# A change to a kernel

A Trainium2 kernel in raw Bass. Each change is traced through the code before it is run; then its result is given, and at the end why.

## The inputs

From the reference program:

~~~python
D_MODEL = 2048
BATCH = 1
SEQ = 256
DEPTH = 1
HEAD_DIM = 128
LRU_BLOCKS = 6
LRU_BD = 128
LRU_W = LRU_BLOCKS * LRU_BD
LRU_C = 8.0
CONV_W = 4
SWA_HEADS = 6
SWA_W = SWA_HEADS * HEAD_DIM
DILATED_PATTERNS = ((128, 1), (512, 4), (2048, 16))
SB_HEADS = 4
SB_W = SB_HEADS * HEAD_DIM
MIX_W = LRU_W + SWA_W + SB_W
IN_W = 2 * LRU_W + 3 * SWA_W + 3 * SB_W
Q_BLOCK = 128
REL_BUCKETS = 32
REL_MAX_DIST = 2048
PEER_HEADS = 8
PEER_NKEYS = 128
PEER_EXPERTS = PEER_NKEYS * PEER_NKEYS
PEER_DQ = 256
PEER_TOPK = 16
TOK_BLOCK = 128
NEG_INF = -1e30
EPS = 1e-6
kernel_name = "hybrid_lru_dilated_stickbreak_peer_block"
_drawn_inputs = setup_inputs
def setup_inputs(seed: int = 0) -> dict:
    key = jax.random.key(seed)
    ks = jax.random.split(key, 24)
    D = D_MODEL
    f32 = jnp.float32
    def nrm(k, shape, s):
        return jax.random.normal(k, shape, f32) * s
    u = jax.random.uniform(ks[13], (DEPTH, LRU_W), f32, minval=0.9, maxval=0.999)
    sig = u ** (1.0 / LRU_C)
    lam = jnp.log(sig) - jnp.log1p(-sig)
    return {
        "x": nrm(ks[0], (BATCH, SEQ, D), 1.0),
        "c": nrm(ks[1], (BATCH, D), 1.0),
        "w_mod": nrm(ks[2], (DEPTH, D, 6 * D), 0.5 * D ** -0.5),
        "b_mod": nrm(ks[3], (DEPTH, 6 * D), 0.02),
        "norm_mix": 1.0 + nrm(ks[4], (DEPTH, D), 0.02),
        "norm_ffn": 1.0 + nrm(ks[5], (DEPTH, D), 0.02),
        "w_in": nrm(ks[6], (DEPTH, D, IN_W), D ** -0.5),
        "conv_w": nrm(ks[7], (DEPTH, CONV_W, LRU_W), CONV_W ** -0.5),
        "conv_b": nrm(ks[8], (DEPTH, LRU_W), 0.02),
        "lru_w_rec": nrm(ks[9], (DEPTH, LRU_BLOCKS, LRU_BD, LRU_BD), LRU_BD ** -0.5),
        "lru_b_rec": nrm(ks[10], (DEPTH, LRU_W), 0.02),
        "lru_w_in": nrm(ks[11], (DEPTH, LRU_BLOCKS, LRU_BD, LRU_BD), LRU_BD ** -0.5),
        "lru_b_in": nrm(ks[12], (DEPTH, LRU_W), 0.02),
        "lru_lambda": lam,
        "rel_bias": nrm(ks[14], (REL_BUCKETS, SWA_HEADS), 0.1),
        "gnorm_lru": 1.0 + nrm(ks[15], (DEPTH, LRU_W), 0.02),
        "gnorm_swa": 1.0 + nrm(ks[16], (DEPTH, SWA_W), 0.02),
        "gnorm_sb": 1.0 + nrm(ks[17], (DEPTH, SB_W), 0.02),
        "w_out": nrm(ks[18], (DEPTH, MIX_W, D), MIX_W ** -0.5),
        "peer_wq": nrm(ks[19], (DEPTH, D, PEER_HEADS * PEER_DQ), D ** -0.5),
        "peer_subkeys": nrm(ks[20], (DEPTH, PEER_HEADS, 2, PEER_NKEYS, PEER_DQ // 2), (PEER_DQ // 2) ** -0.5),
        "peer_u": nrm(ks[21], (DEPTH, PEER_EXPERTS, D), D ** -0.5),
        "peer_v": nrm(ks[22], (DEPTH, PEER_EXPERTS, D), 1.0),
        "final_norm": 1.0 + nrm(ks[23], (D,), 0.02),
    }
def setup_inputs(seed=0):
    import zlib
    import numpy as np
    out = dict(_drawn_inputs(seed))
    spreads = {}
    factors = {'norm_mix': 3.73,
     'conv_b': 2.819,
     'lru_b_rec': 31.574,
     'lru_b_in': 24.613,
     'rel_bias': 3.337,
     'gnorm_lru': 96.27,
     'gnorm_swa': 99.625,
     'gnorm_sb': 124.255,
     'final_norm': 23.201,
     'norm_ffn': 18.718}
    for name, (base, spread) in spreads.items():
        noise = np.random.default_rng([zlib.crc32(name.encode()), seed]).standard_normal(out[name].shape)
        drawn = base * np.exp(spread * noise) if base else spread * noise
        out[name] = jnp.asarray(drawn.astype(out[name].dtype))
    for name, factor in factors.items():
        out[name] = (out[name] * factor).astype(out[name].dtype)
    return out
~~~

## The kernel

This version passes the check below. Parts that the changes do not touch are left out, as marked.

~~~python
from contextlib import ExitStack
import concourse.bass as bass
import numpy as np
from concourse import mybir
P = 128
F32 = mybir.dt.float32
F32R = mybir.dt.float32r
I32 = mybir.dt.int32
U32 = mybir.dt.uint32
ALU = mybir.AluOpType
ACT = mybir.ActivationFunctionType
AX = mybir.AxisListType
T = 256
TT = T // P
D = 2048
KD = D // P
EPS = 1e-6
LRU_N, SWA_H, SB_H = 6, 6, 4
CONV_W = 4
LRU_C = 8.0
HEAD_SCALE = 128.0 ** -0.5
PATTERNS = ((128, 1), (512, 4), (2048, 16))
BUCKETS, MAX_DIST = 32, 2048
NEG_INF = -1e30
TAKEN = -3.0e38
PEER_H, TOPK = 8, 16
HC = 2 * PEER_H
NB = 128
XA, QC, KC, VC, QB, KB, VB, GA, NZ = 0, 6, 10, 14, 18, 24, 30, 36, 42
N_OUT = NZ
N_WQ = N_OUT + KD
N_U = N_WQ + KD
W_RING = 4
N_SLAB = KD
M_G1 = 2 * KD
M_S2 = M_G1 + KD
M_C2 = M_S2 + KD
M_G2 = M_C2 + KD
M_ALL = M_G2 + KD
M_RING0 = 6
M_RING = 4
M_MID = 36
GB = 2
FIRST = 12
EARLY = 20
LAG = 24
NV = NB // GB
assert LAG % (4 * GB) == 0
TAILS = LAG // GB // 4
V_TAIL = NV - 4 * TAILS + 2
GT = 4
TQ = 4
TW = T // TQ
SPREADS = T // GT
HOT_RING = 4
PAR = {}
_at = 0
for _name, _n in (("c", KD), ("norm_mix", KD), ("norm_ffn", KD), ("final_norm", KD), ("b_mod", 6 * KD),
                  ("conv_w", CONV_W * LRU_N), ("conv_b", LRU_N), ("b_rec", LRU_N), ("b_in", LRU_N),
                  ("lam", LRU_N), ("gnorm", LRU_N + SWA_H + SB_H)):
    PAR[_name] = (_at, _n)
    _at += _n
N_PAR = _at
CST = {"ident": (0, P), "iota": (P, P)}
N_CST = 2 * P
MIX = {"after": (0, P), "strict": (P, T), "bar": (P + T, T), "times": (P + 2 * T, T)}
N_MIX = P + 3 * T
N_SHIFT = T + P
class Steps:
    def __init__(self, engine, sem):
        self.engine, self.sem, self.n = engine, sem, 0
    def did(self, ins):
        ins.then_inc(self.sem, 1)
        self.n += 1
        return self.n
    def settle(self, n=None):
        self.engine.wait_ge(self.sem, self.n if n is None else n)
def hybrid_block(nc, xT, par, cst, mixc, shifts, relb, wmod, wst, lruw, subk, vtab, rel_dram, gates_dram, res_dram, out):
    ctx = ExitStack()
    with ctx:
        def sem(name):
            return ctx.enter_context(nc.semaphore(name))
        base = (nc.sbuf_base + 31) // 32 * 32
        size = (nc.sbuf_usable_end - base) // 4 - 8
        ctx.enter_context(nc.sbuf_tensor("slab", [P, size], F32))
        def at(name, kb, shape, dt=F32):
            assert kb * 256 + int(np.prod(shape)) <= size, name
            return nc.alloc_sbuf_tensor_at(name, [P, *shape], dt, offset=base + int(kb * 1024))
# ... lines 89 to 97 left out
        wraw = at("wraw", 13.5, [W_RING, KD, P])
        wlo = at("wlo", 13.5, [W_RING, KD, P], F32R)
        hid = at("hid", 45.5, [KD, T])
        h_lo = at("h_lo", 45.5, [KD, T], F32R)
# ... lines 102 to 114 left out
        th = at("th", 115.5, [LRU_N, T])
        vs = at("vs", 121.5, [TT, SWA_H + SB_H, P])
        relbias = at("relbias", 131.5, [SWA_H, T])
        mix_sb = at("mix_sb", 145.5, [N_MIX])
        csil_row = at("csil_row", 149.5, [D])
        mod_ring = [at(f"mod_ring{i}", 157.5 + 8 * i, [D]) for i in range(M_RING)]
        lw = at("lw", 213.5, [2, LRU_N, P])
        zs0, zs1 = at("zs0", 205.5, [SB_H, T]), at("zs1", 209.5, [SB_H, P])
        e0, e1 = at("e0", 137.5, [SB_H, T]), at("e1", 211.5, [SB_H, P])
        sp0, sp1 = at("sp0", 141.5, [SB_H, T]), at("sp1", 189.5, [SB_H, P])
        yc = at("yc", 61.5 + QC, [SB_H, T])
        l1 = at("l1", 97.5, [SWA_H, T])
        l0 = at("l0", 109.5, [SWA_H, P])
        pt0 = at("pt0", 61.5 + QB, [SWA_H, T])
        pt1 = at("pt1", 61.5 + KB, [SWA_H, P])
        squares1 = at("squares1", 97.5, [KD, T])
        sq_ring = at("sq_ring", 61.5, [4, T])
        res = at("res", 189.5, [KD, T])
        h_hi = at("h_hi", 61.5, [KD, T], F32R)
        chi = at("chi", 173.5, [4, KD, P], F32R)
        qry = at("qry", 213.5, [4, T])
        eqs = at("eqs", 205.5, [PEER_H, T])
        k = 77.5
        score = at("score", k, [TT, HC, P]); k += 16
        left = at("left", k, [TT, HC, P]); k += 16
        cand = at("cand", k, [PEER_H, T]); k += 8
        cleft = at("cleft", k, [PEER_H, T]); k += 8
        subk_sb = at("subk_sb", k, [HC, P]); k += 8
        top_v = at("top_v", k, [TT, HC, TOPK]); k += 2
        top_i = at("top_i", k, [TT, HC, TOPK], U32); k += 2
        top_f = at("top_f", k, [TT, HC, TOPK]); k += 2
        best_i = at("best_i", k, [PEER_H, TOPK], I32); k += 0.5
        half_i = at("half_i", k, [PEER_H, TOPK], I32); k += 0.5
        half_f = at("half_f", k, [PEER_H, TOPK]); k += 0.5
        pick_t = at("pick_t", k, [TT, 3, PEER_H, TOPK]); k += 3
        assert k <= 157.5
        gstage = at("gstage", 85.5, [2, NB, TW])
        hot_a = at("hot_a", 173.5, [HOT_RING, GT, P])
        hot_b = at("hot_b", 181.5, [HOT_RING, GT, P])
        whi = at("whi", 77.5, [W_RING, KD, P], F32R)
        vraw = at("vraw", 109.5, [2 * GB, D])
        vlo = at("vlo", 109.5, [2 * GB, D], F32R)
        vhi = [at("vhi01", 141.5, [2, D], F32R)[:, j] for j in range(2)]
        vhi += [at("vhi23", 157.5, [2, D], F32R)[:, j] for j in range(2)]
        yacc = at("yacc", 173.5, [D])
        gring = at("gring", 181.5, [2, TQ, GB, TW])
        praw = at("praw", 185.5, [2, GB, T])
        plo = at("plo", 185.5, [2, GB, T], F32R)
        phi = at("phi", 189.5, [2, GB, T], F32R)
        act_u = at("act_u", 193.5, [LAG, T])
        y0 = at("y0", 141.5, [D])
        res2 = at("res2", 109.5, [KD, T])
        squares3 = at("squares3", 61.5, [KD, T])
        ps = ctx.enter_context(nc.psum_tensor("ps", [P, 8, 512], F32))
        def banks(b, *shape):
            n = int(np.prod(shape))
            flat = ps[:, b:b + (n + 511) // 512, :].rearrange("p a b -> p (a b)")[:, 0:n]
            names = "abcd"[:len(shape)]
            if len(shape) == 1:
                return flat
            return flat.rearrange(f"p ({' '.join(names)}) -> p {' '.join(names)}",
                                  **{names[i]: shape[i] for i in range(1, len(shape))})
        ps_w = [banks(0, T), banks(1, T)]
# ... lines 178 to 191 left out
        def pcol(name, i=0, n=None):
            a, w = PAR[name]
            return par_sb[:, a + i:a + i + (w - i if n is None else n)]
        def mixcol(name, i=0):
            a, w = MIX[name]
            return mix_sb[:, a + i:a + w]
# ... lines 198 to 205 left out
        def mod_tile(m):
            if m < M_G1:
                slot = m % M_RING0
                return (mod_first[:, slot] if slot < 4 else mod_ring[slot - 4][:]), s_m0[slot], (m // M_RING0 + 1) * 16
            slot, turn = m % M_RING, (m - M_G1) // M_RING
            return mod_ring[slot][:], s_m[slot], (turn + 1) * 16
        def tile_of(tensor, i):
            return tensor[:, bass.ds(i, 1)].rearrange("p o t -> p (o t)")
# ... lines 214 to 216 left out
        s_w = [sem(f"w_loaded{i}") for i in range(W_RING)]
# ... lines 218 to 222 left out
        s_dve, s_act = sem("dve_steps"), sem("act_steps")
# ... lines 224 to 230 left out
        s_modacc, s_modv, s_acc = sem("mod_tiles_added"), sem("mod_parts"), sem("slab_banks_done")
        s_wmm, s_wev = sem("chunk_products"), sem("chunks_evacuated")
        s_conv, s_gate, s_sig, s_a = sem("conv_done"), sem("gates_in_psum"), sem("sigmoids"), sem("a_and_tanh")
        s_var, s_sqrt, s_gelu = sem("lru_scale_squared"), sem("lru_scale"), sem("gate_branch_done")
        s_vt, s_vev = sem("v_transposed"), sem("v_evacuated")
        s_sl, s_slr, s_sm, s_se, s_sp = (sem("swa_logits"), sem("swa_logits_read"), sem("swa_shifted"),
                                         sem("swa_exp"), sem("swa_probs"))
        s_spt, s_spe, s_so = sem("swa_probs_transposed"), sem("swa_probsT_ready"), sem("swa_out")
        s_bz, s_bzr, s_bln, s_bsp = sem("sb_scores"), sem("sb_scores_read"), sem("sb_log"), sem("sb_softplus")
        s_baf, s_bx, s_bex, s_bp, s_bo = (sem("sb_after"), sem("sb_exponent"), sem("sb_expd"), sem("sb_weights"),
                                          sem("sb_out"))
        s_ya, s_yb, s_yc, s_y = sem("ya_ready"), sem("yb_ready"), sem("yc_ready"), sem("y_normed")
        s_sqk = sem("x1_tiles_squared")
        s_sc, s_scr = sem("peer_scores"), sem("peer_scores_read")
        s_gx, s_ge, s_pk, s_pkt, s_pkr = (sem("gate_shifted"), sem("gate_exp"), sem("picks_ready"),
                                          sem("picks_transposed"), sem("picks_read"))
        s_hot, s_gmm, s_gev = sem("one_hots"), sem("gates_spread"), sem("gates_staged")
        s_gst = [sem(f"gates_stored{q}") for q in range(TQ)]
        s_hhi, s_h1, s_h2 = sem("h_hi_tiles"), sem("h1_tiles"), sem("h2_tiles")
        s_chi, s_clo = sem("chunk_hi_halves"), sem("chunk_lo_halves")
        s_whi, s_wlo, s_vhi, s_vlo = sem("w_hi_ready"), sem("w_lo_ready"), sem("v_hi_ready"), sem("v_lo_ready")
        s_pm, s_phi, s_plo = sem("weights_ready"), sem("weights_hi_ready"), sem("weights_lo_ready")
        s_y0mm, s_vmm, s_yadd = sem("y0_group_products"), sem("y1_products"), sem("y1_added")
        s_y0e, s_yt, s_x2, s_o, s_st = (sem("y0_evacuated"), sem("y_transposed"), sem("x2_tiles"), sem("out_tiles"),
                                        sem("out_stored"))
        block = ctx.enter_context(nc.Block())
        def stretch(engine, n0, n1, body, per=4):
            if n1 - n0 >= 2 * per:
                assert (n1 - n0) % per == 0
                with engine.Fori(0, (n1 - n0) // per) as i:
                    for j in range(per):
                        body((n0 + j) % per, i * per + (n0 + j), i, n0 + j)
            else:
                for n in range(n0, n1):
                    body(n % per, n, 0, n)
        def turns(i, n, ring, per=4):
            return i * (per // ring) + (n // ring + 1)
        @block.sync
        def _(sp):
# ... lines 270 to 275 left out
            def load_mod(m):
                tile, loaded, _ = mod_tile(m)
                sp.dma_start(tile, wmod[m]).then_inc(loaded, 16)
            def load_w(slot, n):
                sp.dma_start(wraw[:, slot], wst[bass.ds(n, 1)].rearrange("o p k c -> (o p) k c")).then_inc(s_w[slot], 16)
            for kk in range(M_RING0 // 2):
                load_w(kk, kk)
# ... lines 283 to 297 left out
            for m in range(M_G1 + M_MID, M_G1 + M_MID + 2):
                sp.wait_ge(s_modacc, m - M_RING + 1)
                load_mod(m)
            sp.wait_ge(s_wmm, N_OUT + 2)
            sp.dma_start(subk_sb[:], subk).then_inc(s_subk, 16)
            for m in range(M_G1 + M_MID + 2, M_ALL):
                sp.wait_ge(s_modacc, m - M_RING + 1)
                load_mod(m)
            sp.wait_ge(s_wev, N_WQ)
            sp.dma_start(res_dram, res[:]).then_inc(s_spill, 16)
            def load_v(j, n):
                sp.dma_start(vraw[:, j], vtab[bass.ds(n, 1)].rearrange("o p d -> (o p) d")).then_inc(s_v[j], 16)
            def load_g(half, n):
                sp.dma_start(gring[:, half].rearrange("p q b t -> p q (b t)"),
                             gates_dram[:, :, bass.ds(n * GB, GB), :].rearrange("q a b t -> a q (b t)")).then_inc(s_g[half], 16)
            lead = LAG + W_RING
            for g in range(2):
                for n in range(N_U + LAG + g * GB, N_U + LAG + (g + 1) * GB):
                    sp.wait_ge(s_wmm, n - W_RING + 1)
                    load_w(n % W_RING, n)
                if g == 0:
# ... lines 319 to 323 left out
            def next_group(half, n):
                sp.wait_ge(s_pm, n - 1)
                load_g(half, n)
                sp.wait_ge(s_vmm, n * 4 - 4)
                for j in range(GB):
                    load_v(half * GB + j, n * GB + j)
            with sp.Fori(0, (NB - lead) // 4) as i:
                for g in range(2):
                    for j in range(GB):
                        n = N_U + lead + g * GB + j
                        sp.wait_ge(s_wmm, i * 4 + (n - W_RING + 1))
                        load_w(n % W_RING, i * 4 + n)
                    next_group(g, i * 2 + (2 + g))
            def load_tail(slot, n):
                sp.dma_start(wraw[:, slot].rearrange("p k c -> p (k c)"),
                             vtab[bass.ds(n, 1)].rearrange("o p d -> (o p) d")).then_inc(s_w[slot], 16)
            for g in range(2):
                for j in range(GB):
                    m = N_U + NB + g * GB + j
                    sp.wait_ge(s_wmm, m - W_RING + 1)
                    load_tail(m % W_RING, (V_TAIL + g) * GB + j)
                next_group(g, V_TAIL - 2 + g)
# ... lines 346 to 364 left out
        def _(pe):
            mm = nc.tensor.matmul
            flip = nc.tensor.transpose
            def three(dst, hi, lo, src_hi, src_lo, first, last):
                mm(dst, hi, src_hi, start=first, stop=False)
                mm(dst, hi, src_lo, start=False, stop=False)
                return mm(dst, lo, src_hi, start=False, stop=last)
            def chunk(j, n, i, k, src=hid, between=None, tiles=None, free=None):
                pe.wait_ge(s_wev, n - 1 if free is None else free)
                pe.wait_ge(s_w[j], turns(i, k, W_RING) * 16)
                for kk in range(KD):
                    if tiles:
                        pe.wait_ge(tiles[0], kk + 1)
                    r = mm(ps_w[k % 2], wraw[:, j, kk, :], src[:, kk, :], start=(kk == 0), stop=(kk == KD - 1))
                    if kk == KD - 1:
                        r.then_inc(s_wmm, 1)
                    if between:
                        between(kk)
            def sum_squares(dst, sq, tiles):
                for i, kk in enumerate(tiles):
                    r = mm(dst, ones[:], sq[:, kk, :], start=(i == 0), stop=(i == len(tiles) - 1))
                r.then_inc(s_ssq, 1)
# ... lines 387 to 403 left out
            for kk in range(N_SLAB):
                pe.wait_ge(s_w[kk % W_RING], (kk // W_RING + 1) * 16)
                pe.wait_ge(s_h1, kk + 1)
                for c in range(N_SLAB):
                    r = mm(ps_acc[c], wraw[:, kk % W_RING, c, :], hid[:, kk, :], start=(kk == 0 and c % 2 == 0),
                           stop=(kk == KD - 1), skip_group_check=True)
                    if kk == KD - 1 and c % 2 and c < N_SLAB - 1:
                        r.then_inc(s_acc, 1)
                r.then_inc(s_wmm, 1)
            chunk(16 % 4, 16, 0, 16, free=2)
            chunk(17 % 4, 17, 0, 17, free=4)
            def turn_values(first, rounds):
                for g, (z0, h0) in enumerate(rounds):
                    for i in range(4):
                        tt, h = first[g][i]
                        r = flip(ps_vt[g][:, i, :], z[:, z0 + h, tt * P:(tt + 1) * P], ident)
                    r.then_inc(s_vt, 1)
            pe.wait_ge(s_wev, 18)
            for h in range(SB_H):
                mm(ps_bz0[:, h, :], z[:, KC + h, 0:P], z[:, QC + h, :], start=True, stop=True)
# ... lines 424 to 453 left out
            r.then_inc(s_bo, 1)
            pe.wait_ge(s_wev, 30)
            pe.wait_ge(s_bx, 2)
            for h in range(SWA_H):
# ... lines 458 to 463 left out
            stretch(pe, 30, 36, chunk)
            pe.wait_ge(s_wev, 36)
            pe.wait_ge(s_slr, 2)
            turn_values([[(0, h) for h in range(4)], [(0, 4), (0, 5), (1, 0), (1, 1)], [(1, h) for h in range(2, 6)]],
# ... lines 468 to 490 left out
            def x1_square(tile, n, first=False, last=False):
                pe.wait_ge(s_sqk, n)
                r = mm(ps_ssq[2], ones[:], sq_ring[:, tile % 4, :], start=first, stop=last, skip_group_check=True)
                return r
            def out_chunk(j, n, i, k):
                chunk(j, n, i, k, tiles=(s_y,) if k == N_OUT else None)
                if k > N_OUT:
                    r = x1_square((k - N_OUT - 1) % 4, n - N_OUT, first=(k == N_OUT + 1 and isinstance(n, int)))
                    r.then_inc(s_ssq, 1)
# ... lines 500 to 506 left out
            def scores(hc):
                pe.wait_ge(s_wev, N_WQ + hc + 1)
                if hc >= 4:
                    pe.wait_ge(s_scr, hc - 3)
                for tt in range(TT):
                    r = mm(ps_sc[hc % 4][:, tt, :], qry[:, hc % 4, tt * P:(tt + 1) * P], subk_sb[:, hc, :],
                           start=True, stop=True)
                r.then_inc(s_sc, 1)
            def split_chunk(hc):
                n = N_WQ + hc
                if hc == 2:
                    pe.wait_ge(s_h, KD)
                pe.wait_ge(s_wev, n - 1)
                pe.wait_ge(s_clo, hc - 1)
                for kk in range(KD):
                    r = three(ps_w[n % 2], chi[:, (hc - 2) % 4, kk, :], wlo[:, n % W_RING, kk, :], h_hi[:, kk, :],
                              h_lo[:, kk, :], kk == 0, kk == KD - 1)
                r.then_inc(s_wmm, 1)
            for hc in range(HC):
                if hc < 2:
                    chunk((N_WQ + hc) % 4, N_WQ + hc, 0, N_WQ + hc, src=h32, tiles=None if hc else (s_h2,))
                else:
                    split_chunk(hc)
                if hc:
                    scores(hc - 1)
            def h2_chunk(j, n, i, k):
                chunk(j, n, i, k, src=h32)
            h2_chunk(N_U % 4, N_U, 0, N_U)
            scores(HC - 1)
            for n in range(N_U + 1, N_U + 4):
                h2_chunk(n % 4, n, 0, n)
            stretch(pe, N_U + 4, N_U + FIRST, h2_chunk)
            for tt in range(TT):
                pe.wait_ge(s_pk, tt + 1)
                for i in range(3):
                    r = flip(ps_spread[tt][:, i, :], pick_t[:, tt, i].rearrange("p h k -> p (h k)"), ident)
                r.then_inc(s_pkt, 1)
            pe.wait_ge(s_pkr, 2)
            def spread(r_, n, first=False):
                pe.wait_ge(s_hot, n + 1)
                if not first:
                    pe.wait_ge(s_gev, n - (HOT_RING - 1))
                for t in range(GT):
                    r = mm(ps_spread[r_][:, t, :], hot_a[:, r_, t, :], hot_b[:, r_, t, :], start=True, stop=True)
                r.then_inc(s_gmm, 1)
            per = SPREADS // (EARLY - FIRST)
            def chunk_and_spreads(j, n, i, k):
                def between(kk):
                    if (kk + 1) % (KD // per) == 0:
                        m = (k - N_U - FIRST) * per + kk // (KD // per)
                        spread(m % HOT_RING, i * (4 * per) + m, first=(m < HOT_RING and isinstance(n, int)))
                chunk(j, n, i, k, src=h32, between=between)
            for n in range(N_U + FIRST, N_U + FIRST + 4):
                chunk_and_spreads(n % 4, n, 0, n)
            stretch(pe, N_U + FIRST + 4, N_U + EARLY, chunk_and_spreads)
            def u_block(j, n, i, k):
                if k == N_U + EARLY:
                    pe.wait_ge(s_h, KD)
                pe.wait_ge(s_wlo, n - (N_U + EARLY - 1))
                pe.wait_ge(s_wev, n - 1)
                for kk in range(KD):
                    r = three(ps_w[k % 2], whi[:, j, kk, :], wlo[:, j, kk, :], h_hi[:, kk, :], h_lo[:, kk, :],
                              kk == 0, kk == KD - 1)
                r.then_inc(s_wmm, 1)
            for n in range(N_U + EARLY, N_U + LAG):
                u_block(n % 4, n, 0, n)
# ... lines 573 to 597 left out
            def from_v(g, n, m, **kw):
                v_group(g, n, (s_vlo, m * GB), v_ring[g * GB:g * GB + GB], **kw)
            def from_w(g, n, m, **kw):
                v_group(g, n, (s_wlo, m - (N_U + EARLY)), w_ring[g * GB:g * GB + GB], **kw)
# ... lines 602 to 613 left out
            def turn(i, last=False):
                for g in range(2):
                    from_v(g, i * 4 + (V_TAIL - 2 + g), i * 2 + (V_TAIL - 2 + g))
                for g in range(2):
                    from_w(g, i * 4 + (V_TAIL + g), i * (2 * GB) + (N_U + NB + g * GB), last=(last and g == 1))
# ... lines 619 to 623 left out
            for kk in range(KD):
                if kk >= 4:
                    pe.wait_ge(s_x2, kk - 3)
                flip(banks(kk % 4, TT, P)[:, 0, :], y0[:, kk * P:(kk + 1) * P], ident)
                flip(banks(kk % 4, TT, P)[:, 1, :], yacc[:, kk * P:(kk + 1) * P], ident).then_inc(s_yt, 1)
            for kk in range(KD):
                pe.wait_ge(s_sqk, KD + kk + 1)
# ... lines 631 to 633 left out
        def _(act):
            A = nc.scalar.activation
            own = Steps(act, s_act)
            act.wait_ge(s_par, 16)
            A(csil, pcol("c"), ACT.Exp, scale=-1.0).then_inc(s_silu_e, 1)
            own.did(A(tiny[0], pcol("lam"), ACT.Abs))
            own.settle()
            A(tiny[1], tiny[0], ACT.Exp, scale=-1.0).then_inc(s_lam, 1)
            for q in range(4):
                act.wait_ge(s_x[q], 16)
                A(squares0[:, 4 * q:4 * q + 4], x0[:, 4 * q:4 * q + 4], ACT.Square).then_inc(s_sq, 1)
            act.wait_ge(s_csps, 1)
            A(csil_row[:], ps_csil.rearrange("p k c -> p (k c)"), ACT.Copy).then_inc(s_csrow, 1)
            def root(n, m):
                act.wait_ge(s_ms, n)
                A(ms[:, 0:m, :], ms[:, 0:m, :], ACT.Sqrt).then_inc(s_root, 1)
            root(1, 1)
            act.wait_ge(s_relps, 1)
            A(rel_rows[:], ps[:, 0:SWA_H, 0:N_SHIFT], ACT.Copy).then_inc(s_relrow, 1)
            def load_w(slot, n):
                act.dma_start(wraw[:, slot], wst[bass.ds(n, 1)].rearrange("o p k c -> (o p) k c")).then_inc(s_w[slot], 16)
            def multiplied(j, n, i, k):
                act.wait_ge(s_wmm, n + 1)
                load_w(j, n + 4)
            for kk in range(KD):
# ... lines 659 to 662 left out
                A(hid[:, kk, :], hid[:, kk, :], ACT.Identity, bias=modv[:, 0, kk:kk + 1],
                  scale=coef[:, 0, kk:kk + 1]).then_inc(s_h1, 1)
            for n in (N_SLAB - 3, N_SLAB - 2):
                multiplied(n % 4, n, 0, n)
            for n in range(N_SLAB):
                if n < N_SLAB - 2:
                    act.wait_ge(s_acc, n // 2 + 1)
                elif n == N_SLAB - 2:
                    multiplied((N_SLAB - 1) % 4, N_SLAB - 1, 0, N_SLAB - 1)
                A(z[:, n], ps_acc[n], ACT.Copy).then_inc(s_wev, 1)
            def evac(j, n, i, k):
                multiplied(j, n, i, k)
                A(tile_of(z, n if k < GA else n - GA), ps_w[k % 2], ACT.Copy).then_inc(s_wev, 1)
            stretch(act, 16, 18, evac)
            def values(first, m):
                for g in range(m):
                    act.wait_ge(s_vt, first + g + 1)
                    if first == 0:
                        A(vs[:, g, SWA_H:], ps_vt[g], ACT.Copy).then_inc(s_vev, 1)
                    elif g == 0:
                        A(vs[:, 0, 0:4], ps_vt[0], ACT.Copy).then_inc(s_vev, 1)
                    elif g == 1:
                        own.did(A(vs[:, 0, 4:6], ps_vt[1][:, 0:2], ACT.Copy))
                        A(vs[:, 1, 0:2], ps_vt[1][:, 2:4], ACT.Copy).then_inc(s_vev, 1)
                    else:
                        A(vs[:, 1, 2:6], ps_vt[2], ACT.Copy).then_inc(s_vev, 1)
            values(0, 2)
            stretch(act, 18, 19, evac)
# ... lines 691 to 733 left out
            act.wait_ge(s_spt, 2)
            A(pt0[:, :, P:T], ps_pt1[:, 0], ACT.Copy).then_inc(s_spe, 1)
            A(pt1[:], ps_pt1[:, 1], ACT.Copy).then_inc(s_spe, 1)
            stretch(act, 41, 42, evac)
            act.wait_ge(s_wev, NZ)
            A(z[:, 0:LRU_N], z[:, 0:LRU_N], ACT.Gelu_apprx_tanh).then_inc(s_gelu, 1)
            act.wait_ge(s_yc, 1)
# ... lines 741 to 746 left out
            def square_tile(j, n, i, k):
                multiplied(j, n, i, k)
                act.wait_ge(s_wev, n + 1)
                if not (isinstance(n, int) and n < N_OUT + 4):
                    act.wait_ge(s_ssq, n - (N_OUT + 4) + 1 + 4)
                A(sq_ring[:, (k - N_OUT) % 4, :], tile_of(res, n - N_OUT), ACT.Square).then_inc(s_sqk, 1)
# ... lines 753 to 760 left out
            for kk in range(KD):
                A(h_hi[:, kk, :], hid[:, kk, :], ACT.Identity, bias=modv[:, 3, kk:kk + 1]).then_inc(s_hhi, 1)
            def score_out(hc):
                act.wait_ge(s_sc, hc + 1)
                A(score[:, :, hc, :], ps_sc[hc % 4], ACT.Copy).then_inc(s_scr, 1)
            def chunk_hi(hc):
                slot = (N_WQ + hc) % W_RING
                act.wait_ge(s_w[slot], turns(0, N_WQ + hc, W_RING) * 16)
                if hc == 4:
                    act.wait_ge(s_spill, 16)
                A(chi[:, (hc - 2) % 4], wraw[:, slot], ACT.Copy).then_inc(s_chi, 1)
            chunk_hi(2)
            for hc in range(HC):
                multiplied((N_WQ + hc) % 4, N_WQ + hc, 0, N_WQ + hc)
                if hc >= 4:
                    act.wait_ge(s_sc, hc - 3)
                A(qry[:, hc % 4, :], ps_w[hc % 2], ACT.Copy).then_inc(s_wev, 1)
                if hc:
                    score_out(hc - 1)
                if hc + 3 < HC:
                    chunk_hi(hc + 3)
            def gelu(n, k, b):
                act.wait_ge(s_wmm, n + 1)
                A(tile_of(act_u, b % LAG), ps_w[k % 2], ACT.Gelu_apprx_tanh).then_inc(s_wev, 1)
            def early_gelu(b):
                n = N_U + b
                multiplied(n % 4, n, 0, n)
                gelu(n, n, b)
            act.wait_ge(s_spill, 16)
            early_gelu(0)
            score_out(HC - 1)
            for b in range(1, FIRST):
                early_gelu(b)
                if b in (FIRST // 2 - 1, FIRST - 1):
                    tt = b // (FIRST // 2)
                    act.wait_ge(s_gx, tt + 1)
                    A(pick_t[:, tt, 2], pick_t[:, tt, 2], ACT.Exp).then_inc(s_ge, 1)
            for tt in range(TT):
                act.wait_ge(s_pkt, tt + 1)
                A(picks[:, :, tt * P:(tt + 1) * P], ps_spread[tt][:, 0:3], ACT.Copy).then_inc(s_pkr, 1)
            def w_hi(j, n, i, k):
                act.wait_ge(s_w[j], turns(i, k, W_RING) * 16)
                A(whi[:, j], wraw[:, j], ACT.Copy).then_inc(s_whi, 1)
            per = SPREADS // (EARLY - FIRST)
            for q in range(TQ):
                if q >= 2:
                    act.wait_ge(s_gst[q - 2], 16)
                for b in range(FIRST + 2 * q, FIRST + 2 * q + 2):
                    m0 = (b - FIRST) * per
                    with act.Fori(0, per // HOT_RING) as i:
                        for r_ in range(HOT_RING):
                            act.wait_ge(s_gmm, i * HOT_RING + (m0 + r_ + 1))
                            A(gstage[:, q % 2, :, bass.ds((i * HOT_RING + (m0 - q * 2 * per + r_)) * GT, GT)],
                              ps_spread[r_].rearrange("p t b -> p b t"), ACT.Copy).then_inc(s_gev, 1)
                    early_gelu(b)
                    if q == TQ - 1:
# ... lines 817 to 820 left out
            def v_hi(b, i, m):
                act.wait_ge(s_v[b], i * 16 + (m + 1) * 16)
                A(vhi[b], vraw[:, b], ACT.Copy).then_inc(s_vhi, 1)
            def p_hi(half_, n):
                act.wait_ge(s_pm, n + 1)
                A(phi[:, half_], praw[:, half_], ACT.Copy).then_inc(s_phi, 1)
            for n in range(N_U + EARLY + 2, N_U + LAG):
                w_hi(n % 4, n, 0, n)
# ... lines 829 to 856 left out
            def v_next(g, i, n, m):
                for j in range(GB):
                    v_hi(g * GB + j, i, m)
                p_hi(g, n)
            def w_next(g, i):
                for j in range(GB):
                    k = N_U + NB + g * GB + j
                    w_hi(k % 4, 0, i, k)
                p_hi(g, i * 4 + (V_TAIL + g))
# ... lines 866 to 875 left out
            for u in range(4):
                A(y0[:, u * 512:(u + 1) * 512], ps_y0[u], ACT.Copy).then_inc(s_y0e, 1)
            act.wait_ge(s_vmm, NV * 4)
            for kk in range(KD):
# ... lines 880 to 883 left out
        def _(dve):
            V = nc.vector
# ... lines 886 to 910 left out
            def add_mods(m0, m1):
                for m in range(m0, m1):
                    tile, loaded, count = mod_tile(m)
                    dve.wait_ge(loaded, count)
                    V.scalar_tensor_tensor(tile, tile, 1.0, csil_row[:], ALU.mult, ALU.mult,
                                           accum_out=mod_sum[:, m:m + 1]).then_inc(s_modacc, 1)
            def part_done(part, m0):
                dve.wait_ge(s_modacc, m0 + KD)
                V.tensor_tensor(modv[:, part, :], mod_sum[:, m0:m0 + KD], pcol("b_mod", part * KD, KD),
                                ALU.add).then_inc(s_modv, 1)
            dve.wait_ge(s_lam, 1)
            e, s_, s2, acc = tiny[1], tiny[2], tiny[3], tiny[4]
# ... lines 923 to 942 left out
            for kk in range(KD):
# ... lines 944 to 947 left out
                V.tensor_scalar(coef[:, 0, kk:kk + 1], mod_sum[:, 2 * kk:2 * kk + 1], scale1[:, kk:kk + 1],
                                pcol("norm_mix", kk, 1), ALU.add, ALU.mult).then_inc(s_coef, 1)
            def h_lower(hi, shift, base):
                for kk in range(KD):
                    dve.wait_ge(s_hhi, base + kk + 1)
                    V.scalar_tensor_tensor(h_lo[:, kk, :], hid[:, kk, :], modv[:, shift, kk:kk + 1],
                                           hi[:, kk, :].bitcast(F32), ALU.add, ALU.subtract).then_inc(s_h, 1)
            dve.wait_ge(s_relt, 16)
            dve.wait_ge(s_mix, 16)
            own.did(V.tensor_tensor(relbias[:], relbias[:], mixcol("bar").unsqueeze(1).to_broadcast([P, SWA_H, T]),
                                    ALU.add))
            dve.wait_ge(s_wev, LRU_N)
            for n in range(LRU_N):
                own.did(V.tensor_scalar(cx[:, n, :], z[:, XA + n, :], pcol("conv_w", 3 * LRU_N + n, 1),
# ... lines 962 to 977 left out
            def strict(w):
                return mixcol("strict")[:, 0:w].unsqueeze(1).to_broadcast([P, SB_H, w])
# ... lines 980 to 989 left out
            own.did(V.tensor_tensor(asq, rg[:], rg[:], ALU.mult)); own.settle()
            V.scalar_tensor_tensor(th[:], asq, 1.0, th[:], ALU.add, ALU.mult).then_inc(s_var, 1)
            add_mods(M_G1 + 13, M_G1 + 17)
            dve.wait_ge(s_sqrt, 1)
# ... lines 994 to 1005 left out
            def swa_shift(i, l, src, width):
                dve.wait_ge(s_sl, i + 1)
                V.scalar_tensor_tensor(l[:], src, HEAD_SCALE, relbias[:, :, T - width:T], ALU.mult,
                                       ALU.add).then_inc(s_slr, 1)
                dve.wait_ge(s_slr, i + 1)
                top = stat[:, 8 * i:8 * i + SWA_H]
                own.did(V.tensor_reduce(top, l[:], AX.X, ALU.max)); own.settle()
                V.tensor_tensor(l[:], l[:], top.unsqueeze(2).to_broadcast([P, SWA_H, width]),
                                ALU.subtract).then_inc(s_sm, 1)
            def swa_probs(i, l, width):
                dve.wait_ge(s_se, i + 1)
                times = mixcol("times", T - width).unsqueeze(1).to_broadcast([P, SWA_H, width])
                own.did(V.tensor_tensor(l[:], l[:], times, ALU.mult)); own.settle()
                tot = stat[:, 16 + 8 * i:16 + 8 * i + SWA_H]
                own.did(V.tensor_reduce(tot, l[:], AX.X, ALU.add)); own.settle()
                own.did(V.reciprocal(tot, tot)); own.settle()
                V.tensor_tensor(l[:], l[:], tot.unsqueeze(2).to_broadcast([P, SWA_H, width]), ALU.mult).then_inc(s_sp, 1)
# ... lines 1023 to 1029 left out
            dve.wait_ge(s_gelu, 1)
            dve.wait_ge(s_wmm, NZ)
            V.tensor_tensor(hid[:, 0:LRU_N], th[:], z[:, 0:LRU_N], ALU.mult).then_inc(s_ya, 1)
            dve.wait_ge(s_so, 1)
            V.tensor_copy(hid[:, 6:12], ps_so).then_inc(s_yb, 1)
            def y_tiles(mixer):
                for kk in range(*((0, 6), (6, 12), (12, 16))[mixer]):
                    src = hid[:, kk, :] if kk < 12 else yc[:, kk - 12, :]
                    V.scalar_tensor_tensor(hid[:, kk, :], src, pcol("gnorm", kk, 1), rstd[:, mixer, :], ALU.mult,
                                           ALU.mult).then_inc(s_y, 1)
            mean_root([(ps_ssq[0], 768), (ps_ssq[1], 768), (ps_ssq[2], 512)], 4, 2, y_tiles)
            def x1_tile(j, n, i, k):
                dve.wait_ge(s_wmm, n + 1)
                if k == N_OUT:
                    dve.wait_ge(s_res, 16)
                x_ = tile_of(res, n - N_OUT)
                V.scalar_tensor_tensor(x_, ps_w[k % 2], modv[:, 2, bass.ds(n - N_OUT, 1)], x_, ALU.mult,
                                       ALU.add).then_inc(s_wev, 1)
                m, left_ = M_G1 + M_MID, M_ALL - M_G1 - M_MID
                add_mods(m + (k - N_OUT) * left_ // KD, m + (k - N_OUT + 1) * left_ // KD)
# ... lines 1050 to 1060 left out
            h_lower(h_hi, 3, 0)
            def top16(rows):
                for vals, idx, src, rest in rows:
                    own.did(V.max(vals[:, 0:8], src))
                own.settle()
                for vals, idx, src, rest in rows:
                    own.did(V.match_replace(rest, vals[:, 0:8], src, TAKEN))
                    own.did(V.max_index(idx[:, 0:8], vals[:, 0:8], src))
                own.settle()
                for vals, idx, src, rest in rows:
                    own.did(V.max(vals[:, 8:16], rest))
                own.settle()
                for vals, idx, src, rest in rows:
                    own.did(V.max_index(idx[:, 8:16], vals[:, 8:16], rest))
            def chunk_lo(hc):
                slot = (N_WQ + hc) % W_RING
                dve.wait_ge(s_chi, hc - 1)
                V.tensor_tensor(wlo[:, slot], wraw[:, slot], chi[:, (hc - 2) % 4].bitcast(F32),
                                ALU.subtract).then_inc(s_clo, 1)
            chunk_lo(2)
            for hc in range(HC):
                if hc + 3 < HC:
                    chunk_lo(hc + 3)
                dve.wait_ge(s_scr, hc + 1)
                top16([(top_v[:, tt, hc], top_i[:, tt, hc], score[:, tt, hc], left[:, tt, hc]) for tt in range(TT)])
            own.settle()
            own.did(V.tensor_copy(top_f[:], top_i[:]))
            quad = [P, PEER_H, TOPK, TOPK]
            tri = [P, PEER_H, TOPK]
            c4 = cand[:].rearrange("p h (i j) -> p h i j", i=TOPK)
            e4 = eqs[:].rearrange("p h (i j) -> p h i j", i=TOPK)
            iota4 = iota[:, 0:TOPK].unsqueeze(1).unsqueeze(1).to_broadcast(quad)
            for tt in range(TT):
                tv = top_v[:, tt].rearrange("p (h c) k -> p h c k", c=2)
                tf = top_f[:, tt].rearrange("p (h c) k -> p h c k", c=2)
                gate = pick_t[:, tt, 2]
                own.did(V.tensor_tensor(c4, tv[:, :, 0].unsqueeze(3).to_broadcast(quad),
                                        tv[:, :, 1].unsqueeze(2).to_broadcast(quad), ALU.add))
                own.settle()
                top16([(gate[:, h], best_i[:, h].bitcast(U32), cand[:, h], cleft[:, h]) for h in range(PEER_H)])
                own.settle()
                own.did(V.tensor_copy(stat[:, 0:PEER_H], gate[:, :, 0])); own.settle()
                V.tensor_tensor(gate, gate, stat[:, 0:PEER_H].unsqueeze(2).to_broadcast(tri),
                                ALU.subtract).then_inc(s_gx, 1)
                for c in range(2):
# ... lines 1106 to 1113 left out
                    own.did(V.tensor_reduce(pick_t[:, tt, c], e4, AX.X, ALU.add)); own.settle()
                dve.wait_ge(s_ge, tt + 1)
                tot = stat[:, 8:8 + PEER_H]
                own.did(V.tensor_reduce(tot, gate, AX.X, ALU.add)); own.settle()
# ... lines 1118 to 1120 left out
            def one_hots(r_, n, first=False):
                if not first:
                    dve.wait_ge(s_gmm, n - (HOT_RING - 1))
                V.tensor_tensor(hot_a[:, r_], iota.unsqueeze(1).to_broadcast([P, GT, P]),
                                picks[:, 0, bass.ds(n * GT, GT)].unsqueeze(2).to_broadcast([P, GT, P]), ALU.is_equal)
                for t in range(GT):
                    b, g = (picks[:, i, bass.ds(n * GT + t, 1)] for i in (1, 2))
                    r = V.tensor_scalar(hot_b[:, r_, t, :], iota, b, g, ALU.is_equal, ALU.mult)
                r.then_inc(s_hot, 1)
# ... lines 1130 to 1134 left out
            def w_lo(j, n):
                dve.wait_ge(s_whi, n - (N_U + EARLY - 1))
                V.tensor_tensor(wlo[:, j], wraw[:, j], whi[:, j].bitcast(F32), ALU.subtract).then_inc(s_wlo, 1)
            def v_lo(b, n):
                dve.wait_ge(s_vhi, n + 1)
                V.tensor_tensor(vlo[:, b], vraw[:, b], vhi[b].bitcast(F32), ALU.subtract).then_inc(s_vlo, 1)
            def p_mul(half_, n, first=False):
                dve.wait_ge(s_g[half_], (n - half_) * 8 + 16)
                for j in range(GB):
                    b = n * GB + j
                    r = V.tensor_tensor(praw[:, half_, j].rearrange("p (q t) -> p q t", q=TQ),
                                        tile_of(act_u, b % LAG).rearrange("p (q t) -> p q t", q=TQ),
                                        gring[:, half_, :, j, :], ALU.mult)
                r.then_inc(s_pm, 1)
            def p_lo(half_, n):
                dve.wait_ge(s_phi, n + 1)
                V.tensor_tensor(plo[:, half_], praw[:, half_], phi[:, half_].bitcast(F32),
                                ALU.subtract).then_inc(s_plo, 1)
            for n in range(N_U + EARLY, N_U + LAG):
                w_lo(n % 4, n)
            own.did(V.memset(yacc[:], 0.0)); own.settle()
            for n in range(N_U + LAG, N_U + LAG + GB):
                w_lo(n % 4, n)
            dve.wait_ge(s_wev, N_U + GB)
            p_mul(0, 0)
            v_lo(0, 0)
            v_lo(1, 1)
            p_lo(0, 0)
            def add_y(n):
                for u in range(4):
                    dve.wait_ge(s_vmm, n * 4 + (u + 1))
                    y_ = yacc[:, u * 512:(u + 1) * 512]
                    if not isinstance(n, int) or n:
                        dve.wait_ge(s_yadd, n * 4 + (u - 3))
                    V.tensor_tensor(y_, y_, ps_y1[u % 2], ALU.add).then_inc(s_yadd, 1)
            def ahead(g, i, u_next=True, v_next=True):
                n = i * 2 + g
                if u_next:
                    for j in range(GB):
                        k = N_U + LAG + GB + g * GB + j
                        w_lo(k % 4, i * (2 * GB) + k)
                if v_next:
# ... lines 1177 to 1190 left out
            def v_next(g, n, m):
                p_mul(g, n)
                for j in range(GB):
                    v_lo(g * GB + j, m * GB + j)
                p_lo(g, n)
                add_y(n - 1)
            def w_next(g, n, m):
                p_mul(g, n)
                for j in range(GB):
                    w_lo((N_U + NB + g * GB + j) % 4, m + j)
                p_lo(g, n)
                add_y(n - 1)
# ... lines 1203 to 1209 left out
                w_next(g, NV - 2 + g, N_U + NB + 4 * (TAILS - 1) + g * GB)
            add_y(NV - 1)
            dve.wait_ge(s_back, 16)
            for kk in range(KD):
                dve.wait_ge(s_yt, kk + 1)
                V.scalar_tensor_tensor(res2[:, kk, :], banks(kk % 4, T), modv[:, 5, kk:kk + 1], res2[:, kk, :], ALU.mult,
                                       ALU.add).then_inc(s_x2, 1)
            mean_root([(banks(7, T), D)], 4 + 2 * KD, 4)
            for kk in range(KD):
                V.scalar_tensor_tensor(res2[:, kk, :], res2[:, kk, :], pcol("final_norm", kk, 1), rstd[:, 0, :],
                                       ALU.mult, ALU.mult).then_inc(s_o, 1)
        @block.gpsimd
        def _(pool):
            pool.wait_ge(s_relrow, 1)
            pool.dma_start(rel_dram.rearrange("h (p e) -> p h e", p=P), rel_rows[:]).then_inc(s_reld, 16)
            pool.wait_ge(s_reld, 16)
            pool.dma_start(relbias[:], rel_dram[:, P - 1:P - 1 + P * (N_SHIFT - 1)].rearrange(
                "h (p e) -> p h e", p=P)[:, :, 0:T]).then_inc(s_relt, 16)
            pool.wait_ge(s_spill, 16)
            pool.wait_ge(s_vmm, (NV - 2) * 4)
            pool.dma_start(res2[:], res_dram).then_inc(s_back, 16)
            for q in range(4):
                pool.wait_ge(s_o, 4 * q + 4)
                pool.dma_start(out[:, 4 * q:4 * q + 4], res2[:, 4 * q:4 * q + 4]).then_inc(s_st, 16)
            pool.wait_ge(s_st, 64)
def t5_bucket(dist):
    exact = BUCKETS // 2
    large = exact + (np.log(np.maximum(dist, 1) / exact) / np.log(MAX_DIST / exact) * (BUCKETS - exact)).astype(np.int32)
    return np.where(dist < exact, dist, np.minimum(large, BUCKETS - 1))
def constants():
    p = np.arange(P)[:, None]
    cst = np.zeros((P, N_CST + N_MIX), np.float32)
    def put(name, value):
        a, w = CST[name] if name in CST else (N_CST + MIX[name][0], MIX[name][1])
        cst[:, a:a + w] = value
    put("ident", np.eye(P))
    put("iota", np.arange(P)[None, :])
# ... lines 1247 to 1255 left out
def kernel(x, c, w_mod, b_mod, norm_mix, norm_ffn, w_in, conv_w, conv_b, lru_w_rec, lru_b_rec, lru_w_in, lru_b_in,
# ... lines 1257 to 1260 left out
    A = np.asarray
    def cols(v):
        return A(v).reshape(-1, P).T
# ... lines 1264 to 1267 left out
    def chunks(w):
        return A(w).reshape(KD, P, -1, P).transpose(2, 1, 0, 3)
# ... lines 1270 to 1292 left out
    aps = {k: nc.dram_tensor(k, v.shape, mybir.dt.from_np(v.dtype), kind="ExternalInput").ap() for k, v in arrays.items()}
    gates = nc.dram_tensor("gates_dram", (TQ, P, NB, TW), F32, kind="Internal").ap()
    rel = nc.dram_tensor("rel_dram", (SWA_H, P * N_SHIFT), F32, kind="Internal").ap()
    kept = nc.dram_tensor("x1_dram", (P, KD, T), F32, kind="Internal").ap()
    out = nc.dram_tensor("out", (P, KD, T), F32, kind="ExternalOutput").ap()
# ... lines 1298 to 1302 left out
~~~

## The check

Each version is built for the chip and then run in the instruction-level simulator with its race detector on. The run must end, and the outputs must be finite and agree with the reference within bounds. A version can fail by a data race, a semaphore race, a deadlock, NaN or inf, wrong values, a read of memory that it has not written, or a refusal by the build. The simulator fills memory that was never written with NaN and refuses most reads of bytes that still belong to an earlier tile.

## Change 1, to the kernel above

~~~diff
--- before.py
+++ after.py
@@ -41,8 +41,9 @@
 M_RING = 4
 M_MID = 36
 GB = 2
-FIRST = 12
-EARLY = 20
+PLAIN = 2
+FIRST = 16
+EARLY = 24
 LAG = 24
 NV = NB // GB
 assert LAG % (4 * GB) == 0
@@ -133,10 +134,11 @@
         h_hi = at("h_hi", 61.5, [KD, T], F32R)
         chi = at("chi", 173.5, [4, KD, P], F32R)
         qry = at("qry", 213.5, [4, T])
-        eqs = at("eqs", 205.5, [PEER_H, T])
+        eqs = at("eqs", 77.5, [PEER_H, T])
         k = 77.5
         score = at("score", k, [TT, HC, P]); k += 16
-        left = at("left", k, [TT, HC, P]); k += 16
+        left = at("left", k, [TT, 4, P]); k += 4
+        neg1 = at("neg1", k, [KD, P], F32R); k += 12
         cand = at("cand", k, [PEER_H, T]); k += 8
         cleft = at("cleft", k, [PEER_H, T]); k += 8
         subk_sb = at("subk_sb", k, [HC, P]); k += 8
@@ -148,6 +150,7 @@
         half_f = at("half_f", k, [PEER_H, TOPK]); k += 0.5
         pick_t = at("pick_t", k, [TT, 3, PEER_H, TOPK]); k += 3
         assert k <= 157.5
+        neg = [at("neg0", 149.5, [KD, P], F32R), neg1]
         gstage = at("gstage", 85.5, [2, NB, TW])
         hot_a = at("hot_a", 173.5, [HOT_RING, GT, P])
         hot_b = at("hot_b", 181.5, [HOT_RING, GT, P])
@@ -248,6 +251,8 @@
         s_gst = [sem(f"gates_stored{q}") for q in range(TQ)]
         s_hhi, s_h1, s_h2 = sem("h_hi_tiles"), sem("h1_tiles"), sem("h2_tiles")
         s_chi, s_clo = sem("chunk_hi_halves"), sem("chunk_lo_halves")
+        s_neg = sem("negated_hi_halves")
+        s_elo = [sem(f"early_lo_added{i}") for i in range(2)]
         s_whi, s_wlo, s_vhi, s_vlo = sem("w_hi_ready"), sem("w_lo_ready"), sem("v_hi_ready"), sem("v_lo_ready")
         s_pm, s_phi, s_plo = sem("weights_ready"), sem("weights_hi_ready"), sem("weights_lo_ready")
         s_y0mm, s_vmm, s_yadd = sem("y0_group_products"), sem("y1_products"), sem("y1_added")
@@ -531,11 +536,19 @@
                     scores(hc - 1)
             def h2_chunk(j, n, i, k):
                 chunk(j, n, i, k, src=h32)
+            def early_block(b):
+                n = N_U + b
+                pe.wait_ge(s_wev, n - 1)
+                pe.wait_ge(s_elo[b % 2], (b - PLAIN) // 2 * 16 + 16)
+                for kk in range(KD):
+                    r = three(ps_w[n % 2], chi[:, b % 2, kk, :], neg[b % 2][:, kk, :], h_hi[:, kk, :],
+                              h_lo[:, kk, :], kk == 0, kk == KD - 1)
+                r.then_inc(s_wmm, 1)
             h2_chunk(N_U % 4, N_U, 0, N_U)
             scores(HC - 1)
-            for n in range(N_U + 1, N_U + 4):
-                h2_chunk(n % 4, n, 0, n)
-            stretch(pe, N_U + 4, N_U + FIRST, h2_chunk)
+            h2_chunk((N_U + 1) % 4, N_U + 1, 0, N_U + 1)
+            for b in range(PLAIN, FIRST):
+                early_block(b)
             for tt in range(TT):
                 pe.wait_ge(s_pk, tt + 1)
                 for i in range(3):
@@ -784,13 +797,24 @@
                 A(tile_of(act_u, b % LAG), ps_w[k % 2], ACT.Gelu_apprx_tanh).then_inc(s_wev, 1)
             def early_gelu(b):
                 n = N_U + b
-                multiplied(n % 4, n, 0, n)
+                if b + W_RING < LAG:
+                    multiplied(n % 4, n, 0, n)
                 gelu(n, n, b)
+            def early_hi(b):
+                n = N_U + b
+                act.wait_ge(s_w[n % W_RING], turns(0, n, W_RING) * 16)
+                act.wait_ge(s_wmm, n - 1)
+                A(chi[:, b % 2], wraw[:, n % W_RING], ACT.Copy)
+                A(neg[b % 2][:], wraw[:, n % W_RING], ACT.Copy, scale=-1.0).then_inc(s_neg, 1)
             act.wait_ge(s_spill, 16)
+            early_hi(PLAIN)
             early_gelu(0)
             score_out(HC - 1)
+            early_hi(PLAIN + 1)
             for b in range(1, FIRST):
                 early_gelu(b)
+                if PLAIN + 1 < b + 1 < FIRST:
+                    early_hi(b + 1)
                 if b in (FIRST // 2 - 1, FIRST - 1):
                     tt = b // (FIRST // 2)
                     act.wait_ge(s_gx, tt + 1)
@@ -1082,7 +1106,7 @@
                 if hc + 3 < HC:
                     chunk_lo(hc + 3)
                 dve.wait_ge(s_scr, hc + 1)
-                top16([(top_v[:, tt, hc], top_i[:, tt, hc], score[:, tt, hc], left[:, tt, hc]) for tt in range(TT)])
+                top16([(top_v[:, tt, hc], top_i[:, tt, hc], score[:, tt, hc], left[:, tt, hc % 4]) for tt in range(TT)])
             own.settle()
             own.did(V.tensor_copy(top_f[:], top_i[:]))
             quad = [P, PEER_H, TOPK, TOPK]
@@ -1152,6 +1176,7 @@
                                 ALU.subtract).then_inc(s_plo, 1)
             for n in range(N_U + EARLY, N_U + LAG):
                 w_lo(n % 4, n)
+            dve.wait_ge(s_gmm, SPREADS)
             own.did(V.memset(yacc[:], 0.0)); own.settle()
             for n in range(N_U + LAG, N_U + LAG + GB):
                 w_lo(n % 4, n)
@@ -1225,6 +1250,10 @@
             pool.wait_ge(s_reld, 16)
             pool.dma_start(relbias[:], rel_dram[:, P - 1:P - 1 + P * (N_SHIFT - 1)].rearrange(
                 "h (p e) -> p h e", p=P)[:, :, 0:T]).then_inc(s_relt, 16)
+            for b in range(PLAIN, FIRST):
+                pool.wait_ge(s_neg, b - PLAIN + 1)
+                pool.dma_start(neg[b % 2][:], wraw[:, (N_U + b) % W_RING],
+                               accum_op=ALU.add).then_inc(s_elo[b % 2], 16)
             pool.wait_ge(s_spill, 16)
             pool.wait_ge(s_vmm, (NV - 2) * 4)
             pool.dma_start(res2[:], res_dram).then_inc(s_back, 16)
~~~

### Trace

1. Hunks, in order.
 - Constants: `PLAIN = 2`, `FIRST` 12→16, `EARLY` 20→24, which now equals `LAG`.
 - SBUF: `eqs` moves 205.5→77.5. `left` shrinks to 4 KB at 93.5. `neg1` takes 8 KB at 97.5 and `neg0` 8 KB at 149.5.
 - Semaphores: `s_neg` and `s_elo[0..1]` are new.
 - PE: blocks 2..15 use `early_block`, reading `chi` slots 0/1 and `neg`.
 - ACT: `early_hi` writes `chi` and `neg`. `early_gelu` loads only for b < 20.
 - DVE: `left` is indexed by `hc % 4`. `wait_ge(s_gmm, SPREADS)` precedes the memset of `yacc`.
 - Pool: 14 accumulating DMAs add `wraw` into `neg`.

2. Layout. `score` 77.5–93.5, `left` 93.5–97.5, `neg1` 97.5–105.5 and a pad to 109.5, so `cand` and everything after it keep their addresses. `pick_t` ends at 144, and `neg0` is 149.5–157.5. Its earlier owner `csil_row` was last read by `add_mods`. Those sums feed `modv`, then `h_lower`, `s_h`, and the products counted by `s_wmm >= N_U + 1`, which `early_hi(2)` awaits. That closes `neg0`.

3. Does `eqs` at 77.5–85.5 destroy live scores? DVE writes it after all 32 `top16` rows and `own.settle()`, and ACT's last score write was awaited by `s_scr >= 16`. The old place would now meet `act_u` slots 12–19 (205.5–213.5), since gelus 12..15 run before the picks; the move removes that. The next owner of 77.5 is `whi` slot 0, after `s_pk` has passed through PE and ACT.

4. `left[:, tt, hc % 4]`: hc=4 reuses the slot of hc=0. All users are DVE, and the settles of hc=1..3 lie between. Closed.

5. `early_hi` by hand, N_U = 74.
 - b=2: n=76, slot 0, waits `s_wmm >= 75`, so chunk 74 is done. Chunk 73 (hc=15) and chunk 72 (hc=14), the last readers of `chi` slots 1 and 0, are done too.
 - b=3: slot 1, `s_wmm >= 76`. PE reaches chunk 75 with `s_wev >= 74`, already true.
 - b=4: issued after `early_gelu(3)`, waits `s_wmm >= 77`, so block 2 has freed `chi[0]` and `neg[0]`.
 - b=15: issued after gelu 14. `PLAIN + 1 < b + 1 < FIRST` gives 4..15, so 14 calls match the 14 Pool trips.

6. Counts. PE at b=2 and 3 waits `s_elo[0]` and `s_elo[1]` >= 16, at b=4 `s_elo[0]` >= 32, at b=15 `(13//2)*16+16` = 112 on `s_elo[1]`, which is its seventh DMA. Two DMAs of one parity never fly together, because `early_hi(b)` awaits block b−2, which awaited the first.

7. Deadlock? Block 3 needs `s_wev >= 76`, given by gelu(1) before `early_gelu(3)`. Block 4 needs gelu(2) and the DMA after `early_hi(4)`. At b=7 ACT waits `s_gx >= 1` and at b=15 `s_gx >= 2`. DVE needs only `s_ge >= 1` between them, and that is given at b=7. No cycle.

8. The DMA's operands. Source and destination are both [128,16,128], 8 KB contiguous per partition. Accumulating and casting into float32r both belong to the GpSimd queue according to the Trainium skill's DMA page. The value is `-hi + raw`, the low half. No other access of `neg` overlaps it. `wraw` was awaited by ACT through `s_w` and is reloaded only after `s_wmm`, which follows `s_elo`. `wlo` is not written in this phase, so the raw bytes survive.

9. The first ACT copy into `chi` has no increment, but ACT is strict FIFO and the second copy's increment leads through the DMA to PE. Before the change, `one_hots` relied on the last instruction in the same manner on DVE. No concrete failure follows here.

10. Spreads. `hot_a` (173.5) and `hot_b` (181.5) cover `chi` slots 0/1. PE flips the picks after block 15, so `s_pkt` orders the one-hots later (the DVE wait is in omitted lines). Chunks 16..23 carry 8 spreads each, 64 in all. `yacc` lies over `hot_a`, and the new `s_gmm >= 64` closes that. `gring` lies over `hot_b`; its first load is omitted, but it needs stored gates.

11. Loads. ACT's `early_gelu(19)` loads block 23. SP's first is block 24 after `s_wmm >= N_U + 21`, when chunk 20 is finished. No block is loaded twice.

12. What happens where `EARLY == LAG`? PE's `range(N_U + EARLY, N_U + LAG)` for `u_block` and DVE's first `w_lo` loop become empty, consistently. DVE continues with `range(N_U + LAG, N_U + LAG + GB)`, blocks 24 and 25, awaiting `s_whi >= 1` and `>= 2`.

13. ACT's loop is `range(N_U + EARLY + 2, N_U + LAG)`. Before: blocks 22, 23. Its start shows that the high halves of `EARLY` and `EARLY + 1` (20, 21) are made earlier, which can only be under `if q == TQ - 1:`. The code after the loop then had to begin at block 24. After the change, the earlier pair is 24 and 25 if it follows `EARLY` or `b`, and the loop is empty. The next block due is 26.

14. Do the unchanged following lines begin at 26? They are left out. A start written as `N_U + LAG` gives 24 again. A start written from `EARLY` as +4 gives 28 and skips 26 and 27. An expression such as a maximum of `LAG` and `EARLY + 2` would fit both versions. The same question hangs over the gelus of blocks 22 and 23 if they lag the high halves by two. No printed line closes this.

15. Consequence of the repeat: `w_hi` awaits only `s_w`. The second copy of block 24 reads `wraw[:, 2]` and writes `whi[:, 2]`. DVE's `w_lo` was released by the first copy's `s_whi = 1`, and it reads `whi` and writes `wlo[:, 2]`, which are the same bytes as `wraw[:, 2]` (both at 13.5). Nothing orders the two, and `s_whi` then stays two ahead for all later blocks. That is a data race. A skip would instead starve `s_whi` and hang.

16. Weighing. The printed new machinery (`neg`, `s_elo`, `eqs`, `yacc`) closes. The open place is the ACT hand-over at `EARLY == LAG`, where the printed start `EARLY + 2` overshoots `LAG` by two and no hunk adjusts what follows. The likeliest failure is a data race on `wraw`/`wlo` or `whi` around block 24. Because the continuation is unseen, a pass remains quite possible.

Verdict before the run: it fails with a data race (chance of passing: 50 in 100).

### Result

The version passed the check. It also gave the right result on a Trainium2 chip.

## Why change 1 passed

A near version failed with a data race:

~~~text
RaceCondition: Single-core race (core 0)
WRITE(act_u_132) without proper synchronization with prior op READ(eqs_102) which is DVE instruction #592, but this WRITE is only synchronized with DVE instructions through #526.
Prior Instruction I-7578 : DVE TensorReduce wait:S[dve_steps]>=364 out=[dt.float32@pick_t_115_set+512:[[768, 128], [1, 128]]] in=[dt.float32@eqs_102_set:[[2048, 128], [16, 128], [1, 16]]] op=AluOpType.add axis=AxisListType.X  update:S[dve_steps]++1
[cut]
~~~

From that version to this one:

~~~diff
--- before.py
+++ after.py
@@ -135,5 +135,5 @@
         chi = at("chi", 173.5, [4, KD, P], F32R)
         qry = at("qry", 213.5, [4, T])
-        eqs = at("eqs", 205.5, [PEER_H, T])
+        eqs = at("eqs", 77.5, [PEER_H, T])
         k = 77.5
         score = at("score", k, [TT, HC, P]); k += 16
@@ -1177,4 +1177,5 @@
             for n in range(N_U + EARLY, N_U + LAG):
                 w_lo(n % 4, n)
+            dve.wait_ge(s_gmm, SPREADS)
             own.did(V.memset(yacc[:], 0.0)); own.settle()
             for n in range(N_U + LAG, N_U + LAG + GB):
~~~

The easiest place to break is the scratch `eqs`. At 205.5 it is 8 KB, ending at 213.5; `act_u` starts at 193.5 with 1 KB a slot, so it covers slots 12 to 19. With `FIRST = 16`, gelus 12 to 15 run before ACT waits for `s_pkt`. The last DVE signal ACT takes before gelu 12 is `s_gx >= 1`, and DVE goes on using `eqs` after giving it.

The near version's message names that pair: a write of `act_u` against a `TensorReduce` reading `eqs` into `pick_t` + 512 elements, which is tt = 1, c = 1. The write is ordered only through DVE #526, the read is #592; #526 is likely the `s_gx` step.

At 77.5 `eqs` ends at 85.5, where `gstage` begins. Of the tensors live in that phase it covers only `score`, whose ACT writes were awaited through `s_scr` and whose DVE reads are settled; `whi` slot 0 takes the same bytes later, behind `s_pkt`. Before the change, `FIRST = 12` put gelu 12 behind `s_pkt`, hence behind `s_pk`.

The other line, `dve.wait_ge(s_gmm, SPREADS)`, orders the `yacc` memset after the 64 spreads that read `hot_a` on the same bytes, now that the `w_lo` loop before it is empty. The message does not show that fault; not run alone.

The rule, from the code and the message: different engines touching the same bytes, at least one of them writing, need a semaphore path.

The trace in hindsight. Steps 15 and 16 went wrong; steps 13 and 14 are not shown false, and step 14 even named a maximum as a form that fits both versions. From `range(N_U + EARLY + 2, N_U + LAG)` being empty, step 14 listed possible forms of unseen lines. Step 15 then followed one of them, a second high half of block 24, to "That is a data race", and step 16 made it the forecast. The repeat was assumed; no printed line makes it, so it should have stayed an open doubt and not carried the verdict. The pass shows that no such race arose in the run.

The printed code already answered the real risks. Step 3 found that the old `eqs` meets `act_u` slots 12 to 19 and that the move removes it. Step 10 found that `s_gmm >= 64` protects `hot_a` under `yacc`. Their counts hold: N_U = 74, 64 spreads, 14 accumulating DMAs, 112 on `s_elo[1]`. Step 3 could have added the exact border with `gstage` at 85.5. These deliberate repairs deserved more weight than the guessed continuation.

To carry over. When a phase boundary moves so that writes of a ring start earlier, list every scratch buffer lying over the newly early slots and find the semaphore that ends its last read. When such a move empties a loop, check which ordering its waits gave to the next write.
